# A change to a kernel

A Trainium2 kernel in raw Bass. Each change is traced through the code before it is run; then its result is given, and at the end why.

## The inputs

From the reference program:

~~~python
D_MODEL = 1024
BATCH = 1
SEQ = 512
DEPTH = 2
CHUNK = 64
Q_BLOCK = 128
N_MIXERS = 2
ATTN_HEADS = 8
ATTN_HEAD_DIM = 64
ATTN_WIDTH = ATTN_HEADS * 2 * ATTN_HEAD_DIM
ROPE_DIM = ATTN_HEAD_DIM // 4
ROPE_THETA = 500000.0
CONV_WIDTH = 3
CONV_CH = D_MODEL
D_FF = -(-8 * D_MODEL // (3 * 256)) * 256
ALPHA = (2 * DEPTH) ** 0.25
BETA = (8 * DEPTH) ** -0.25
N_ATTN_LAYERS = (DEPTH + 1) // 2
N_CONV_LAYERS = DEPTH // 2
LN_EPS = 1e-5
NEG_INF = -1e30
DEPTH_2 = 1
N_HEADS_ATTN = 8
N_KV_HEADS = 2
HEAD_DIM_ATTN = 64
ATTN_GROUP = N_HEADS_ATTN // N_KV_HEADS
WINDOW = 128
ATTN_BLOCK = WINDOW
N_REL_BUCKETS = 32
REL_MAX_DISTANCE = 128
N_HEADS_MLSTM = 4
HEAD_DIM_MLSTM = 128
MLSTM_CHUNK = 64
CONV_WIDTH_2 = 5
ATTN_Q_W = N_HEADS_ATTN * HEAD_DIM_ATTN
ATTN_KV_W = N_KV_HEADS * HEAD_DIM_ATTN
MLSTM_W = N_HEADS_MLSTM * HEAD_DIM_MLSTM
MLSTM_GATE_W = 2 * 2 * N_HEADS_MLSTM
MERGE_W = 2 * D_MODEL
D_IN_PROJ = sum(IN_SPLITS)
N_GROUPS = 4
EXPERTS_PER_GROUP = 8
TOP_K_EXPERT = 2
def setup_inputs(seed=0):
    out = dict(first_inputs(seed))
    for name, value in second_inputs(seed + 1).items():
        if name != "x":
            out[name + "_2"] = value
    return out
def setup_inputs(seed=0):
    import zlib
    import numpy as np
    out = dict(_drawn_inputs(seed))
    spreads = {}
    factors = {'attn_lambda_q2': 5.712,
     'attn_subln_g': 2.909,
     'norm1_g_2': 3.376,
     'attn_q_gain_2': 6.664,
     'attn_k_gain_2': 7.375,
     'attn_sink_2': 8.0,
     'mlstm_conv_b_2': 18.733,
     'mlstm_out_gain_2': 4.933,
     'merge_b_2': 7.072,
     'norm2_g_2': 2.704,
     'b_router_group_2': 3.343,
     'b_router_expert_2': 3.149}
    for name, (base, spread) in spreads.items():
        noise = np.random.default_rng([zlib.crc32(name.encode()), seed]).standard_normal(out[name].shape)
        drawn = base * np.exp(spread * noise) if base else spread * noise
        out[name] = __import__('jax').numpy.asarray(drawn.astype(out[name].dtype))
    for name, factor in factors.items():
        out[name] = (out[name] * factor).astype(out[name].dtype)
    return out
~~~

## The kernel

This version passes the check below. Parts that the changes do not touch are left out, as marked.

~~~python
import math
from contextlib import ExitStack, contextmanager
import numpy as np
import concourse.bass as bass
from concourse import mybir
F32 = mybir.dt.float32
F32R = mybir.dt.float32r
I32 = mybir.dt.int32
U32 = mybir.dt.uint32
ALU = mybir.AluOpType
ACT = mybir.ActivationFunctionType
AX_X = mybir.AxisListType.X
P = 128
SEQ = 512
TILES = SEQ // P
D = 1024
DC = D // P
BANKF = 512
HEADS = 8
DH = 64
# ... lines 21 to 30 left out
DH2 = 64
KVH = 2
GROUP = HEADS // KVH
NREL = 2 * P + 2 * P
BUCKETS = 32
MH = 4
TAPS = 5
PADT = TAPS // 2
QW, KVW, MW = 512, 128, 512
# ... lines 40 to 49 left out
HALFB = P // 2
MORE = 16
UNITS = EXPERTS + MORE
PAIRS = UNITS // 2
SLOTS = 12
ROUND = 8388608.0
# ... lines 56 to 61 stand in the diff
    def add(self, k=1):
        self.n += k
        return self.now
    @property
    def now(self):
        return self.start + self.n
    def mod(self, m):
        return (self.first + self.n) % m
@contextmanager
def turns(eng, n, per):
    if isinstance(n, int) and n < 1:
        return
    first = {c: c.now for c in per}
    with eng.Fori(0, n) as i:
# ... lines 76 to 78 left out
        for c, k in per.items():
            assert c.n == k, (c.sem, c.n, k)
    for c, k in per.items():
        c.start, c.n, c.first = first[c] + n * k, 0, first[c] + n * k
def groups(eng, n, per, body):
    if n >= 2:
        with turns(eng, n // 2, {c: 2 * k for c, k in per.items()}) as i:
            body(i * 2)
            body(i * 2 + 1)
    if n % 2:
        body(n - 1)
def build(nc, A, out):
    ctx = ExitStack()
    with ctx:
        base = (nc.sbuf_base + 63) // 64 * 64
        at = [base]
        def place(name, shape, dt, where=at):
            size = int(np.prod(shape[1:])) * 4
            t = nc.alloc_sbuf_tensor_at(name, shape, dt, offset=where[0])
            where[0] += (size + 31) // 32 * 32
            return t
        def sem(name):
            return ctx.enter_context(nc.semaphore(name))
        wraw = place("wraw", [P, RING, 2, BANKF], F32)
        whi = place("whi", [P, RING, 2, BANKF], F32R)
        wlo = place("wlo", [P, RING, 2, BANKF], F32R)
        xhi = place("xhi", [P, DC, SEQ], F32R)
        xlo = place("xlo", [P, DC, SEQ], F32R)
# ... lines 107 to 109 left out
        ident = place("ident", [P, P], F32)
# ... lines 111 to 113 left out
        nmax = place("nmax", [P, 2, 2], F32)
        lsum = place("lsum", [P, 2, 2], F32)
        rsum = place("rsum", [P, 2, 2], F32)
# ... lines 117 to 142 left out
        ad = [arena]
        q2T = place("q2T", [P, HEADS // 2, SEQ], F32, ad)
        k2T = place("k2T", [P, KVH, SEQ], F32, ad)
        v2 = place("v2", [P, TILES, KVW], F32, ad)
        qkm = place("qkm", [P, 2 * MH, SEQ], F32, ad)
        vm = place("vm", [P, TILES * MH, P + 1], F32, ad)
# ... lines 149 to 154 stand in the diff
        ds2 = place("ds2", [P, 64], F32, ad)
        vecs = place("vecs", [P, 96], F32, ad)
        at2 = [ad[0]]
        relb = place("relb", [P, HEADS, 3 * P], F32, at2)
        am = [ad[0]]
        wt = place("wt", [P, 2, SEQ], F32, am)
        hacc = place("hacc", [P, TILES, MH, P], F32, am)
        ag = [tail]
        qn = place("qn", [P, TILES, BANKF], F32, ag)
        sq2 = place("sq2", [P, TILES, BANKF], F32, ag)
        ag = [tail]
        gwraw = place("gwraw", [P, DC, 16], F32, [tail + 16384])
        gwhi = place("gwhi", [P, DC, 4, 32], F32R, [tail + 16384 + 512])
        gwlo = place("gwlo", [P, DC, 4, 32], F32R, [tail + 16384 + 512 + 4096])
# ... lines 169 to 176 stand in the diff
        assert au[0] <= tail
        ar = [ad[0]]
        rwraw = place("rwraw", [P, DC, ROUTE], F32, ar)
        rwhi = place("rwhi", [P, DC, ROUTE], F32R, ar)
        rwlo = place("rwlo", [P, DC, ROUTE], F32R, ar)
# ... lines 182 to 221 left out
        before = gb[:, 1, 384:512]
# ... lines 223 to 228 left out
        relrows = nc.dram_tensor("relrows", [HEADS, P * NREL], F32, kind="Internal").ap()
        y2d = nc.dram_tensor("y2d", [TOP * SEQ, D], F32, kind="Internal").ap()
        x2d = nc.dram_tensor("x2d", [SEQ, D], F32, kind="Internal").ap()
        ps = ctx.enter_context(nc.psum_tensor("ps", [P, 8, BANKF], F32))
# ... lines 233 to 235 left out
        w_used = sem("w_used")
        acc_free = sem("acc_free")
# ... lines 238 to 240 left out
        xn_ready = sem("xn_ready")
# ... lines 242 to 276 left out
        rel_stored = sem("rel_stored")
        relb_in = sem("relb_in")
# ... lines 279 to 281 left out
        gw_split = sem("gw_split")
        n2_ms = sem("n2_ms")
        n2_sd = sem("n2_sd")
        n2_done = sem("n2_done")
        n2_turned = sem("n2_turned")
        gate_full = sem("gate_full")
        gate_arg = sem("gate_arg")
# ... lines 289 to 294 stand in the diff
        c2_full = sem("c2_full")
        c2_max = sem("c2_max")
        c2_exp = sem("c2_exp")
        c2_prob = sem("c2_prob")
        c2_turned = sem("c2_turned")
        c2_keptT = sem("c2_keptT")
        c2_out = sem("c2_out")
        ya_hi = sem("ya_hi")
        ya_lo = sem("ya_lo")
        cols_full = sem("cols_full")
        cols_kept = sem("cols_kept")
# ... lines 306 to 310 left out
        sw_ready = sem("sw_ready")
        num_full = sem("num_full")
        num_kept = sem("num_kept")
# ... lines 314 to 350 left out
        def sc2(k, w):
            return scr[:, 0, (k % 2) * 512:(k % 2) * 512 + w]
        def pT2(k, w):
            return scr[:, 1, (k % 2) * 512:(k % 2) * 512 + w]
# ... lines 355 to 361 left out
        def _(sp):
            pair = [0]
            loads = [Count(w_loaded[s]) for s in range(RING)]
            hi, lo = Count(w_hi), Count(w_lo)
# ... lines 366 to 376 left out
            def moe_loads(sp):
                wx = A["l_expert"]
                sp.wait_ge(w_used, pair[0])
                def load_experts(ea, eb, i=None):
                    for s in range(SLOTS):
                        if i is not None:
                            sp.wait_ge(m_used, i * SLOTS + (s + 1))
                        src = wx[bass.ds(eb if s % 2 else ea, 1), s // 2, :, :].rearrange("e p n -> p (e n)")
                        sp.dma_start(wexp[s][:, :], src).then_inc(m_loaded[s], 16)
                load_experts(0, 1)
                for t in range(TILES):
                    sp.wait_ge(xn_ready, 16 + t + 1)
                    sp.dma_start(x2d[t * P:(t + 1) * P, :], scr[:, t % 2, :]).then_inc(x2_stored[t % 2], 16)
                sp.wait_ge(routed, 1)
# ... lines 391 to 395 left out
                sp.wait_ge(y_stored, more * 16 + 32)
                for t in range(TILES):
                    for k in range(TOP):
                        sp.dma_start(wexp[2 * t + k][:, 0:D], y2d[k * SEQ + t * P:k * SEQ + (t + 1) * P, :]).then_inc(y_in[t], 16)
                for t in range(TILES):
                    sp.wait_ge(xn_ready, 20 + t + 1)
                    sp.dma_start(out[0, t * P:(t + 1) * P, :], hres[:, t, :]).then_inc(out_done, 16)
                sp.wait_ge(out_done, 16 * TILES)
# ... lines 404 to 411 left out
            def looped(n, parts):
                j0 = pair[0]
                with sp.Fori(0, n) as g:
                    for u in range(RING):
                        s = (j0 + u) % RING
                        sp.wait_ge(w_hi, g * RING + (j0 + u - RING + 1))
                        sp.wait_ge(w_lo, g * RING + (j0 + u - RING + 1))
                        for dst, src in parts(g, u, s):
                            sp.dma_start(dst, src).then_inc(w_loaded[s], 16)
                pair[0] += n * RING
            def ffn_stream(layer):
# ... lines 423 to 426 left out
                looped(FC // 2, lambda g, u, s: [(wraw[:, s, :, part * H:(part + 1) * H], w[:, 2 * u:2 * u + 2, bass.ds(g * H, H)])
                                                 for part, w in enumerate((wg, wu))])
                rows_stream(wd, FC)
            ffn_stream(0)
            wc = A["conv_w_in"][0].rearrange("(k p) (three n) -> p k three n", p=P, three=3)
            looped(DC, lambda g, u, s: [(wraw[:, s, :, part * P:(part + 1) * P], wc[:, 2 * u:2 * u + 2, part, bass.ds(g * P, P)])
                                        for part in range(3)])
            rows_stream(A["conv_w_out"][0].rearrange("(k p) n -> p k n", p=P), DC)
            ffn_stream(1)
            w2 = A["w_in_2"][0].rearrange("(k p) n -> p k n", p=P)
            def block_stream(w, c0, cols, chunks=DC):
# ... lines 438 to 443 stand in the diff
            block_stream(w2, COL_VM, MW)
            block_stream(w2, COL_OM, MW)
            looped(4, lambda g, u, s: [(wraw[:, s, :, :], w2[:, 2 * u:2 * u + 2, bass.ds(g * BANKF + COL_MG, BANKF)])])
            wba = A["w_branch_attn_2"][0].rearrange("(k p) n -> p k n", p=P)
            wbm = A["w_branch_mlstm_2"][0].rearrange("(k p) n -> p k n", p=P)
            for half in range(2):
                block_stream(wba, half * BANKF, BANKF, 4)
                block_stream(wbm, half * BANKF, BANKF, 4)
# ... lines 452 to 455 left out
        def _(act):
            loads = [Count(w_loaded[s]) for s in range(RING)]
            hi, step = Count(w_hi), Count(act_step)
            used = Count(w_used)
            xthi = Count(xt_hi)
            sd = Count(sd_ready)
            def split(cols=BANKF, dmas=1, slot=None):
                s = hi.mod(RING)
                act.wait_ge(w_loaded[s], loads[s].add(16 * dmas))
                if hi.first + hi.n >= RING:
                    act.wait_ge(w_used, hi.now - (RING - 1))
                act.copy(whi[:, s, :, 0:cols], wraw[:, s, :, 0:cols]).then_inc(w_hi, 1)
                hi.add()
            def xt_split(t):
                act.wait_ge(xt_full, xthi.now + 1)
# ... lines 471 to 473 left out
            def roots(t):
                t_ = t
                act.wait_ge(ms_ready, sd.now + 1)
# ... lines 477 to 519 left out
            for k in range(U1 + 4):
                if k < U1:
# ... lines 522 to 526 left out
                    for c in range(2):
                        act.activation(prob[:, u % 2, c, 0:nk], ps[:, 2 * (u % 2) + c, 0:nk], ACT.Exp,
                                       bias=nmax[:, u % 2, c:c + 1],
# ... lines 530 to 562 left out
            def product_groups(n, dmas, cols, take, keep, next_split):
                per = {c: RING for c in (hi, used)} | {c: 1 for c in (free, kh, side)}
                per |= {c: 16 * dmas for c in loads}
                def body(g, following):
# ... lines 567 to 569 left out
                    act.wait_ge(acc_free, free.now)
                    par = free.mod(2)
                    take(par).then_inc(side_ready, 1)
                    side.add()
                    act.wait_ge(acc_free, free.add())
# ... lines 575 to 608 left out
            act.dma_start(vecs[:, :], A["l_vecs"]).then_inc(vec_in, 16)
            act.dma_start(cut[:, :, :], A["c_cut"]).then_inc(vec_in, 16)
            n2s = Count(n2_sd)
            def root2(cols):
                act.wait_ge(n2_ms, n2s.now + 1)
                act.activation(ds2[:, 0:cols], ds2[:, 0:cols], ACT.Sqrt).then_inc(n2_sd, 1)
                n2s.add()
            for _ in range(RING):
                split(cols=2 * KVW)
            root2(32)
# ... lines 619 to 666 stand in the diff
                    act.activation(sc2(k, w), sc2(k, w), ACT.Exp, bias=nmax[:, 0, k % 2:k % 2 + 1],
# ... lines 668 to 689 stand in the diff
                    t0, t1 = ((si + 1) * P, SEQ) if d == 0 else (0, si * P)
                    if n >= 2:
                        act.wait_ge(sw_ready, n - 1)
                    a = acol[:, si, 64 * d + h:64 * d + h + 1]
                    dia = slice(si * P, (si + 1) * P)
                    if t1 > t0:
                        act.activation(wt[:, n % 2, t0:t1], ps[:, 4, t0:t1], ACT.Exp, bias=a).then_inc(wt_part, 1)
                    act.activation(wt[:, n % 2, dia], ps[:, 5, dia], ACT.Exp, bias=a).then_inc(wt_ready, 1)
            act.wait_ge(hm_ms, 1)
            act.activation(ds2[:, 0:16], ds2[:, 0:16], ACT.Sqrt).then_inc(hm_sd, 1)
            act.wait_ge(hm_gain, 1)
            act.copy(xhi[:, 4:8, :], scr4).then_inc(ym_hi, 1)
            for half in range(2):
                for _ in range(RING):
                    split()
                act.wait_ge(u_sum, half + 1)
                act.copy(uhi[:, 4 * half:4 * half + 4, :], mgs[:, 4 * half:4 * half + 4, :]).then_inc(u_hi, 1)
# ... lines 707 to 716 left out
            def keep_tokens(n):
                act.wait_ge(xg_turned, n + 1)
                act.copy(mx[:, :, :].rearrange("p (b c) n -> p b (c n)", b=2), ps[:, 4:6, :]).then_inc(mx_ready, 1)
            def gate(n):
# ... lines 721 to 723 left out
                act.activation(gsil[:, :], ps[:, 0, :], ACT.Silu).then_inc(g_silu, 1)
# ... lines 725 to 731 left out
        def _(pool):
            lo = Count(w_lo)
            def split(cols=BANKF, slot=None):
                s = lo.mod(RING)
                pool.wait_ge(w_hi, lo.now + 1)
                pool.tensor_tensor(wlo[:, s, :, 0:cols], wraw[:, s, :, 0:cols],
                                   whi[:, s, :, 0:cols].bitcast(F32), ALU.subtract).then_inc(w_lo, 1)
                lo.add()
            def splits(n, cols=BANKF):
                with turns(pool, n // RING, {lo: RING}):
                    for _ in range(RING):
                        split(cols)
                for _ in range(n % RING):
                    split(cols)
# ... lines 746 to 749 left out
            splits(FC // 2 * 4 + FC)
            splits(4)
            pool.wait_ge(gw_in, 16)
            pool.wait_ge(xn_ready, 4 * 4)
            pool.memset(gwhi[:, :, :, :].bitcast(F32), 0.0).then_inc(pool_step, 1)
            pool.memset(gwlo[:, :, :, :].bitcast(F32), 0.0).then_inc(pool_step, 1)
            pool.wait_ge(pool_step, 2)
            g4 = gwraw[:, :, :].rearrange("p k (q h) -> p k q h", h=4)
            pool.tensor_copy(gwhi[:, :, :, 0:4], g4).then_inc(pool_step, 1)
# ... lines 759 to 771 stand in the diff
            pool.tensor_copy(rwhi[:, :, :], rwraw[:, :, :]).then_inc(pool_step, 1)
            pool.wait_ge(pool_step, 4)
            pool.tensor_tensor(rwlo[:, :, :], rwraw[:, :, :], rwhi[:, :, :].bitcast(F32), ALU.subtract).then_inc(rw_split, 1)
            pool.wait_ge(w_lo, lo.now)
            pool.wait_ge(w_used, lo.now)
# ... lines 777 to 786 left out
            steps = Count(idx_now)
            def column(m, n):
                if steps.n or not isinstance(n, int):
                    pool.wait_ge(idx_now, steps.now)
                pool.tensor_copy(nowi[:, m, 0:1], idx[:, m, bass.ds(n, 1)]).then_inc(idx_now, 1)
                pool.wait_ge(idx_now, steps.add())
                pool.tensor_tensor(mark[:, :], ident[:, 0:1], ident[:, 0:1], ALU.mult).then_inc(idx_now, 1)
# ... lines 794 to 813 left out
        def _(dve):
            step = Count(dve_step)
            used, free, tfull = Count(w_used), Count(acc_free), Count(tile_full)
            ms, xn, xtlo = Count(ms_ready), Count(xn_ready), Count(xt_lo)
            gbs = Count(gb_in)
            def run(ins, count=step):
                ins.then_inc(count.sem, 1)
                dve.wait_ge(count.sem, count.add())
# ... lines 822 to 951 left out
            def product_groups(n, make, low):
                def body(g):
                    par = free.mod(2)
# ... lines 955 to 974 left out
            def gated(g, par):
                run(dve.tensor_tensor(upad[:, 2:2 + SEQ], scr[:, 0, 0:SEQ], ps[:, 4 * par + 1, :], ALU.mult))
                y = scr[:, 0, SEQ:2 * SEQ]
                tap = lambda k: cw[:, k, bass.ds(g, 1)]
# ... lines 979 to 990 left out
            def rms_tile(t, gain, base):
# ... lines 992 to 996 left out
                dve.wait_ge(sd_ready, ms.now)
# ... lines 998 to 1007 left out
            def head_norm(v, s, n, cols):
                run(dve.tensor_tensor(s, v, v, ALU.mult))
                run(dve.tensor_reduce(ds2[:, 0:n], s, AX_X, ALU.add))
                run(dve.tensor_scalar(ds2[:, 0:n], ds2[:, 0:n], 1.0 / DH2, RMS_EPS, ALU.mult, ALU.add), n2m)
                dve.wait_ge(n2_sd, n2m.now)
# ... lines 1013 to 1048 stand in the diff
                run(dve.scalar_tensor_tensor(R_(3, i), R_(0, f), 0.0, R_(2, f), ALU.min, ALU.subtract))
                run(dve.tensor_tensor_scan(rev(R_(4, i)), rev(R_(3, i)), rev(R_(5, i)), 0.0, ALU.add, ALU.add))
                run(dve.tensor_tensor(arow[i, :], R_(0, i), R_(4, i), ALU.subtract))
# ... lines 1052 to 1113 stand in the diff
                h, d = divmod(u, 2)
                if d == 0:
                    dve.wait_ge(st_full, h + 1)
                for si in range(TILES):
                    n = u * TILES + si
                    t0, t1 = (si * P, SEQ) if d == 0 else (0, (si + 1) * P)
# ... lines 1120 to 1160 left out
            for half in range(2):
                ga_, gm_ = mgs[:, 4 * half:4 * half + 4, :], mgs[:, 8 + 4 * half:12 + 4 * half, :]
                for g in (ga_, gm_):
                    par = free.mod(2)
# ... lines 1165 to 1298 left out
        def _(pe):
# ... lines 1300 to 1302 left out
            def pair_ready(ahead=0):
                pe.wait_ge(w_lo, pair.now + 1 + ahead)
            def three(dst, ahi, alo, bhi, blo, start, stop):
                pe.matmul(dst, ahi, bhi, start=start, stop=False)
                pe.matmul(dst, ahi, blo, start=False, stop=False)
                return pe.matmul(dst, alo, bhi, start=False, stop=stop)
# ... lines 1309 to 1326 left out
            def feature_group(banks, chunks=DC, first=0):
                par = free.mod(2)
                if free.first + free.n >= 2:
                    pe.wait_ge(acc_free, free.now - 1)
                for u in range(chunks // 2):
                    pair_ready()
                    s = pair.mod(RING)
                    for c in range(2):
                        k = 2 * u + c
                        for b in range(banks):
                            f = slice(b * P, (b + 1) * P)
                            mm = three(ps[:, 4 * par + b, :], whi[:, s, c, f], wlo[:, s, c, f],
                                       xhi[:, first + k, :], xlo[:, first + k, :], k == 0, k == chunks - 1)
                    mm.then_inc(w_used, 1)
                    pair.add()
                free.add()
# ... lines 1343 to 1353 left out
            def row_sums(ahi, alo, chunks):
                steps = [(k, half) for k in range(0, chunks, 2) for half in range(2)]
                body, last = steps[:-RING], steps[-RING:]
                for n, (k0, half) in enumerate(body):
                    pair_ready()
                    s = pair.mod(RING)
                    for c in range(2):
                        for t in range(TILES):
                            tok = slice(t * P, (t + 1) * P)
# ... lines 1363 to 1366 left out
                for t in range(TILES):
                    tok = slice(t * P, (t + 1) * P)
# ... lines 1369 to 1406 left out
            def scores(u):
# ... lines 1408 to 1411 left out
                for c in range(2):
                    part = slice(c * DH, (c + 1) * DH)
# ... lines 1414 to 1440 left out
            pe.wait_ge(o_kept, U1)
# ... lines 1442 to 1451 left out
            pe.wait_ge(acc_free, free.now)
# ... lines 1453 to 1456 left out
            ffn(normed)
            def token_cols(cols):
                if free.first + free.n >= 2:
                    pe.wait_ge(acc_free, free.now - 1)
                token_group(cols)
# ... lines 1462 to 1530 stand in the diff
                if d == 0:
                    if u:
                        pe.wait_ge(sw_ready, u * TILES)
                    for si in range(TILES):
                        mm = pe.matmul(ps[:, si, :], qkm[:, MH + h, si * P:(si + 1) * P], qkm[:, h, :], start=True, stop=True)
# ... lines 1536 to 1546 left out
                pe.wait_ge(sw_ready, (u + 1) * TILES)
                if u:
                    pe.wait_ge(num_kept, u)
                for t in range(TILES):
                    ss = range(t + 1) if d == 0 else range(t, TILES)
                    for si in ss:
                        mm = pe.matmul(ps[:, 6 + t // 2, (t % 2) * 129:(t % 2) * 129 + 129], scr4[:, si, t * P:(t + 1) * P],
                                       vm[:, si * MH + h, :], start=(si == ss[0]), stop=(si == ss[-1]))
                mm.then_inc(num_full, 1)
            pe.wait_ge(hm_done, 1)
            for h in range(MH):
# ... lines 1558 to 1563 stand in the diff
                    feature_group(4, 4, 4 * branch)
            pe.wait_ge(acc_free, free.now)
            pe.wait_ge(u_lo, 2)
            row_sums(uhi, ulo, DC)
            turn_normed(normed)
            pe.wait_ge(rw_split, 1)
            for t in range(TILES):
                tok = slice(t * P, (t + 1) * P)
# ... lines 1572 to 1597 left out
            def hidden(n):
# ... lines 1599 to 1601 left out
                for quad in range(2):
                    for bank in range(2):
                        s = 4 * quad + 2 * bank
                        for half in range(2):
                            pe.wait_ge(m_loaded[s + half], n * 16 + 16)
# ... lines 1607 to 1638 left out
V_QG, V_KG, V_GATE = 0, 1, 2
V_SINK = 3
V_CONVB = 11
V_OG = 19
V_MERGE = 23
V_CONV = 39
def buckets():
    rel = np.arange(NREL) - (2 * P - 1)
    half, exact = BUCKETS // 2, BUCKETS // 4
# ... lines 1648 to 1674 left out
        np.repeat(a.astype(np.float32).reshape(TILES, P, 1, HALF), 8, axis=2).transpose(1, 0, 2, 3))
# ... lines 1676 to 1683 left out
def layout(v):
# ... lines 1685 to 1688 left out
    vec[:, V_QG] = np.tile(v["attn_q_gain_2"][0], 2)
# ... lines 1690 to 1719 left out
~~~

## The check

Each version is built for the chip and then run in the instruction-level simulator with its race detector on. The run must end, and the outputs must be finite and agree with the reference within bounds. A version can fail by a data race, a semaphore race, a deadlock, NaN or inf, wrong values, a read of memory that it has not written, or a refusal by the build. The simulator fills memory that was never written with NaN and refuses most reads of bytes that still belong to an earlier tile. The race detector takes semaphore waits and drains, with what follows from them, as order. Queue order serves between TensorE's matmuls and transposes, except in the row-tile case below; on another engine it does not order a compute instruction's write after an earlier compute instruction's read, whatever the distance. It also counts as data races, when nothing orders them, two engines on one PSUM bank and 32-partition quadrant, reads included; two matmuls from different row tiles of one tiling mode into one bank and quadrant; and two Pool instructions in which different Q7 cores both read or both write the same 16 partitions, the cores being counted from each operand's start partition. A wait on an engine's compute instruction covers its earlier compute instructions. Most reads of SBUF or PSUM bytes last written under another tensor's name are refused, padding included.

## Change 1, to the kernel above

~~~diff
--- before.py
+++ after.py
@@ -56,6 +56,19 @@
 HUGE = 3e38
 RING = 4
 U1 = TILES * HEADS
+PARTS = (5, 4, 5, 4, 5, 4, 5)
+KM, VM, OM, MG = 0, 1, 2, 3
+def schedule():
+    steps = []
+    for g, n in enumerate(PARTS):
+        counts = (2, 2, 1, 2, 1) if n == 5 else (2, 2, 2, 2)
+        u = 0
+        for c in counts:
+            steps.append([(g, (u + i) // 2, (u + i) % 2) for i in range(c)])
+            u += c
+    return steps
+STEPS = schedule()
+ENDED = {sum(PARTS[:g + 1]): g for g in range(len(PARTS))}
 class Count:
     def __init__(self, sem):
         self.sem, self.start, self.n, self.first = sem, 0, 0, 0
@@ -149,6 +162,7 @@
         som = place("som", [P, TILES, MW], F32, ad)
         tail = ad[0]
         mgs = place("mgs", [P, 2 * DC, SEQ], F32, ad)
+        ad[0] += 128
         negM = place("negM", [P, SEQ], F32, ad)
         acol = place("acol", [P, TILES, 68], F32, ad)
         enm = place("enm", [P, TILES, 68], F32, ad)
@@ -169,8 +183,8 @@
         rows = place("rows", [P, 6, SEQ], F32, [tail])
         nmrow = place("nmrow", [P, SEQ], F32, [tail + 12288])
         arow = place("arow", [P, SEQ], F32, [tail + 14336])
-        cpad = place("cpad", [P, MH, SEQ + 2 * PADT], F32, [tail])
-        cacc = place("cacc", [P, 2, SEQ], F32, [tail + 16384 + 9216])
+        cpad = [place(f"cpad{m}", [P, MH, SEQ + 2 * PADT], F32, [tail + 16384 + m * 8256]) for m in range(2)]
+        assert tail + 16384 + 2 * 8256 <= tail + 32768 + 128
         au = [arena]
         uhi = place("uhi", [P, DC, SEQ], F32R, au)
         ulo = place("ulo", [P, DC, SEQ], F32R, au)
@@ -289,6 +303,10 @@
         gate_exp = sem("gate_exp")
         gate_ln = sem("gate_ln")
         gate_rows = sem("gate_rows")
+        q2_kept = sem("q2_kept")
+        qm_kept = sem("qm_kept")
+        bank_free = sem("bank_free")
+        ya_kept = sem("ya_kept")
         conv_done = sem("conv_done")
         conv_silu = sem("conv_silu")
         vm_kept = sem("vm_kept")
@@ -438,6 +456,11 @@
                 for k in range(0, chunks, 2):
                     load(lambda s: [(wraw[:, s, :, 0:cols], w[:, k:k + 2, c0:c0 + cols])])
             block_stream(w2, COL_Q, QW)
+            sp.wait_ge(rel_stored, 16)
+            sp.wait_ge(xn_ready, 16)
+            for h in range(HEADS):
+                src = relrows[h, P - 1:P - 1 + P * (NREL - 1)].rearrange("(q c) -> q c", c=NREL - 1)[:, 0:3 * P]
+                sp.dma_start(relb[:, h, :], src).then_inc(relb_in, 16)
             block_stream(w2, COL_K, 2 * KVW)
             block_stream(w2, COL_QM, MW)
             block_stream(w2, COL_QM + MW, MW)
@@ -619,48 +642,44 @@
             for _ in range(RING):
                 split()
             root2(8)
+            for _ in range(RING - 1):
+                split()
             for d in range(2):
                 f = slice(64 * d + 32, 64 * d + 36)
                 act.wait_ge(gate_arg, d + 1)
                 act.activation(rows[f, 1, :], rows[f, 1, :], ACT.Exp).then_inc(gate_exp, 1)
+            for d in range(2):
+                f = slice(64 * d + 32, 64 * d + 36)
                 act.wait_ge(gate_exp, d + 1)
                 act.activation(rows[f, 2, :], rows[f, 1, :], ACT.Ln, bias=1.0).then_inc(gate_ln, 1)
             act.wait_ge(vec_in, 32)
-            for m in range(2):
-                for _ in range(RING):
-                    split()
-                for c in range(MH):
-                    n = m * MH + c
-                    act.wait_ge(conv_done, n + 1)
-                    act.activation(qkm[:, n, :], cacc[:, n % 2, :], ACT.Silu, bias=vecs[:, V_CONVB + n:V_CONVB + n + 1]).then_inc(conv_silu, 1)
-            for _ in range(RING):
-                split()
-            for _ in range(RING):
-                split()
-            used.add(4 * 6)
-            free.add(6)
-            act.wait_ge(w_used, used.now)
-            par = free.mod(2)
-            act.wait_ge(acc_free, free.now)
-            act.activation(som[:, :, :], ps[:, 4 * par:4 * par + 4, :], ACT.Sigmoid).then_inc(acc_free, 1)
-            free.add()
-            def merge_gates(g, following):
-                for _ in range(RING):
-                    following()
-                act.wait_ge(w_used, used.add(RING))
-                par = free.mod(2)
+            used.add(4 * 3)
+            first = used.now
+            left = [4 * len(PARTS) - (RING - 1)]
+            def side_kept(g):
+                act.wait_ge(w_used, first + 4 * (g + 1))
                 for b in range(4):
-                    ins = act.activation(mgs[:, bass.ds(g * 4 + b, 1), :].rearrange("p c n -> p (c n)"), ps[:, 4 * par + b, :],
-                                         ACT.Sigmoid, bias=vecs[:, bass.ds(g * 4 + (V_MERGE + b), 1)])
-                ins.then_inc(acc_free, 1)
-                free.add()
-            groups(act, 3, {hi: RING, used: RING, free: 1} | {c: 16 for c in loads}, lambda g: merge_gates(g, lambda: split()))
-            merge_gates(3, lambda: split())
-            for k in range(4 * HEADS + 2):
-                if k < 4 * HEADS:
+                    if g == OM:
+                        ins = act.activation(som[:, b, :], ps[:, 4 + b, :], ACT.Sigmoid)
+                    else:
+                        n = 4 * (g - MG) + b
+                        ins = act.activation(mgs[:, n, :], ps[:, 4 + b, :], ACT.Sigmoid, bias=vecs[:, V_MERGE + n:V_MERGE + n + 1])
+                    ins.then_inc(bank_free, 1)
+            def keep_probs(j):
+                n, h = divmod(j, HEADS)
+                w = (min(n + 2, TILES) - max(n - 1, 0)) * P
+                act.wait_ge(c2_turned, j + 1)
+                if j >= 2:
+                    act.wait_ge(c2_out, j - 1)
+                act.copy(pT2(j, w), ps[:, 2, 0:w]).then_inc(c2_keptT, 1)
+            for k in range(U1 + 2):
+                if ENDED.get(k, VM) >= OM:
+                    side_kept(ENDED[k])
+                if 1 <= k <= U1:
+                    keep_probs(k - 1)
+                if k < U1:
                     n, h = divmod(k, HEADS)
-                    lo_, hi_ = max(n - 1, 0), min(n + 2, TILES)
-                    w = (hi_ - lo_) * P
+                    w = (min(n + 2, TILES) - max(n - 1, 0)) * P
                     act.wait_ge(c2_max, k + 1)
                     if k >= 2:
                         act.wait_ge(c2_prob, k - 1)
@@ -668,22 +687,26 @@
                                    accum_out=lsum[:, 0, k % 2:k % 2 + 1]).then_inc(c2_exp, 1)
                     act.activation(lsum[:, 1, k % 2:k % 2 + 1], vecs[:, V_SINK + h:V_SINK + h + 1], ACT.Exp,
                                    bias=nmax[:, 0, k % 2:k % 2 + 1]).then_inc(c2_exp, 1)
-                if 1 <= k <= 4 * HEADS:
-                    j = k - 1
-                    n, h = divmod(j, HEADS)
-                    w = (min(n + 2, TILES) - max(n - 1, 0)) * P
-                    act.wait_ge(c2_turned, j + 1)
-                    if j >= 2:
-                        act.wait_ge(c2_out, j - 1)
-                    act.copy(pT2(j, w), ps[:, 2 + j % 2, 0:w]).then_inc(c2_keptT, 1)
+                    for _ in range(1 if k == 0 else sum(c for _, _, c in STEPS[k - 1])):
+                        if left[0]:
+                            left[0] -= 1
+                            split()
+                if 10 <= k < 14:
+                    for n in range(2 * (k - 10), 2 * (k - 10) + 2):
+                        act.wait_ge(conv_done, n + 1)
+                        act.activation(qkm[:, n, :], qkm[:, n, :], ACT.Silu, bias=vecs[:, V_CONVB + n:V_CONVB + n + 1]).then_inc(conv_silu, 1)
                 if k >= 2 and k % HEADS == 1:
-                        n = (k - 2) // HEADS
-                        act.wait_ge(c2_out, k - 1)
-                        act.copy(xhi[:, 0:4, n * P:(n + 1) * P], ps[:, 4 + n % 2, :].rearrange("p (c n) -> p c n", n=P)).then_inc(ya_hi, 1)
+                    n = (k - 2) // HEADS
+                    act.wait_ge(c2_out, k - 1)
+                    act.copy(q2T[:, :, n * P:(n + 1) * P], ps[:, 3, :].rearrange("p (c n) -> p c n", n=P)).then_inc(ya_kept, 1)
+            used.add(4 * len(PARTS))
             act.wait_ge(cols_kept, 2)
             act.activation(enm[:, :, :], enm[:, :, :], ACT.Exp).then_inc(enm_ready, 1)
             for u in range(2 * MH):
                 h, d = divmod(u, 2)
+                if u == 4:
+                    for _ in range(RING):
+                        split()
                 act.wait_ge(mrow_full, u + 1)
                 for si in range(TILES):
                     n = u * TILES + si
@@ -759,13 +782,13 @@
             pool.wait_ge(pool_step, 3)
             pool.tensor_tensor(gwlo[:, :, :, 0:4], g4, gwhi[:, :, :, 0:4].bitcast(F32), ALU.subtract).then_inc(gw_split, 1)
             splits(4, 2 * KVW)
-            splits(4 * 4)
-            splits(4 * 4)
-            pool.wait_ge(rel_stored, 16)
+            splits(4 * 8)
+            pool.wait_ge(w_used, lo.now)
+            pool.wait_ge(ya_kept, TILES)
+            pool.tensor_copy(xhi[:, 0:4, :], q2T[:, :, :]).then_inc(ya_hi, 1)
+            pool.wait_ge(ya_hi, 1)
+            pool.tensor_tensor(xlo[:, 0:4, :], q2T[:, :, :], xhi[:, 0:4, :].bitcast(F32), ALU.subtract).then_inc(ya_lo, 1)
             splits(4)
-            for h in range(HEADS):
-                src = relrows[h, P - 1:P - 1 + P * (NREL - 1)].rearrange("(q c) -> q c", c=NREL - 1)[:, 0:3 * P]
-                pool.dma_start(relb[:, h, :], src).then_inc(relb_in, 16)
             splits(4)
             splits(8)
             pool.wait_ge(route_in, 48)
@@ -1013,36 +1036,41 @@
                 run(dve.reciprocal(ds2[:, 0:n], ds2[:, 0:n]))
                 return ds2[:, 0:n].unsqueeze(2).to_broadcast([P, n, DH2])
             dve.wait_ge(w_used, used.add(4))
-            run(dve.tensor_copy(qn[:, :, :], ps[:, 0:4, :]))
+            run(dve.tensor_copy(qn[:, :, :], ps[:, 0:4, :]), free)
             q3 = qn[:, :, :].rearrange("p t (h e) -> p (t h) e", e=DH2)
             s3 = sq2[:, :, :].rearrange("p t (h e) -> p (t h) e", e=DH2)
             b3 = head_norm(q3, s3, 32, QW)
             run(dve.tensor_tensor(q3, q3, b3, ALU.mult), n2d)
-            dve.wait_ge(n2_turned, 1)
-            run(dve.tensor_scalar(q2T[:, :, :], ps[:, 0:4, :], vecs[:, V_QG:V_QG + 1], DH2 ** -0.5, ALU.mult, ALU.mult), free)
             dve.wait_ge(w_used, used.add(4))
             k3 = sq2[:, 0, :].rearrange("p (t e) -> p t e", e=KVW)
-            run(dve.tensor_copy(v2[:, :, :], ps[:, 4:8, KVW:2 * KVW]))
             run(dve.tensor_copy(k3, ps[:, 4:8, 0:KVW]))
+            run(dve.tensor_copy(v2[:, :, :], ps[:, 4:8, KVW:2 * KVW]), free)
             kh3 = sq2[:, 0, :].rearrange("p (g e) -> p g e", e=DH2)
             b3 = head_norm(kh3, sq2[:, 1, :].rearrange("p (g e) -> p g e", e=DH2), 8, KVW)
-            kd = qn[:, :, :].rearrange("p a b -> p (a b)")[:, 0:4 * 256].rearrange("p (g c e) -> p g c e", c=2, e=DH2)
+            kd = sq2[:, 2:4, :].rearrange("p a b -> p (a b)").rearrange("p (g c e) -> p g c e", c=2, e=DH2)
             run(dve.tensor_tensor(kd[:, :, 0, :], kh3, b3, ALU.mult))
             run(dve.tensor_tensor(kd[:, :, 1, :], kh3, b3, ALU.mult), n2d)
+            qk_ = Count(q2_kept)
+            dve.wait_ge(n2_turned, 1)
+            run(dve.tensor_scalar(q2T[:, :, :], ps[:, 4:8, :], vecs[:, V_QG:V_QG + 1], DH2 ** -0.5, ALU.mult, ALU.mult), qk_)
             dve.wait_ge(n2_turned, 2)
-            run(dve.tensor_scalar(k2T[:, :, :], ps[:, 4:6, :], vecs[:, V_KG:V_KG + 1], None, ALU.mult), free)
+            run(dve.tensor_scalar(k2T[:, :, :], ps[:, 4:6, :], vecs[:, V_KG:V_KG + 1], None, ALU.mult), qk_)
             dve.wait_ge(gate_full, 1)
             ga, gr = Count(gate_arg), Count(gate_rows)
             R_ = lambda n, sl: rows[sl, n, :]
-            run(dve.tensor_scalar(rows[:, 0, :], ps[:, 0, :], vecs[:, V_GATE:V_GATE + 1], None, ALU.add), free)
+            run(dve.tensor_scalar(rows[:, 0, :], ps[:, 6, :], vecs[:, V_GATE:V_GATE + 1], None, ALU.add), qk_)
+            for d in range(2):
+                f = slice(64 * d + 32, 64 * d + 36)
+                run(dve.scalar_tensor_tensor(R_(1, f), R_(0, f), -1.0, R_(0, f), ALU.mult, ALU.min), ga)
             run(dve.memset(rows[:, 5, :], 0.0))
             run(dve.memset(arow[:, :], 0.0))
             run(dve.memset(nmrow[:, :], 0.0))
             run(dve.memset(negM[:, :], 0.0))
-            for d in range(2):
-                f = slice(64 * d + 32, 64 * d + 36)
-                run(dve.scalar_tensor_tensor(R_(1, f), R_(0, f), -1.0, R_(0, f), ALU.mult, ALU.min), ga)
-            for d in range(2):
+            for m in range(2):
+                run(dve.memset(cpad[m][:, :, 0:PADT], 0.0))
+                run(dve.memset(cpad[m][:, :, PADT + SEQ:2 * PADT + SEQ], 0.0))
+            run(dve.memset(vm[:, :, P:P + 1], 1.0))
+            def gate_scan(d):
                 f, i = slice(64 * d + 32, 64 * d + 36), slice(64 * d, 64 * d + 4)
                 rev = (lambda a: a) if d == 0 else (lambda a: a[:, ::-1])
                 dve.wait_ge(gate_ln, d + 1)
@@ -1052,62 +1080,53 @@
                 run(dve.tensor_tensor_scan(rev(R_(3, i)), rev(arow[i, :]), rev(arow[i, :]), 0.0, ALU.max, ALU.max))
                 run(dve.tensor_scalar(negM[i, :], R_(3, i), -1.0, None, ALU.mult))
                 run(dve.tensor_tensor(nmrow[i, :], negM[i, :], R_(4, i), ALU.subtract), gr)
-            ck = Count(cols_kept)
-            dve.wait_ge(cols_full, 1)
-            run(dve.tensor_copy(acol[:, :, :], ps[:, 0, 0:4 * 68].rearrange("p (t c) -> p t c", c=68)), ck)
-            run(dve.tensor_copy(enm[:, :, :], ps[:, 1, 0:4 * 68].rearrange("p (t c) -> p t c", c=68)), ck)
-            cv = Count(conv_done)
-            run(dve.memset(cpad[:, :, 0:PADT], 0.0))
-            run(dve.memset(cpad[:, :, PADT + SEQ:2 * PADT + SEQ], 0.0))
-            for m in range(2):
-                par = free.mod(2)
-                dve.wait_ge(w_used, used.add(4))
-                run(dve.tensor_copy(cpad[:, :, PADT:PADT + SEQ], ps[:, 4 * par:4 * par + 4, :]), free)
-                for c in range(MH):
-                    n = m * MH + c
-                    y = cacc[:, n % 2, :]
-                    tap = lambda k: vecs[:, V_CONV + n * TAPS + k:V_CONV + n * TAPS + k + 1]
-                    if n >= 2:
-                        dve.wait_ge(conv_silu, n - 1)
-                    run(dve.tensor_scalar(y, cpad[:, c, 0:SEQ], tap(0), None, ALU.mult))
-                    for k in range(1, TAPS):
-                        run(dve.scalar_tensor_tensor(y, cpad[:, c, k:k + SEQ], tap(k), y, ALU.mult, ALU.add), cv if k == TAPS - 1 else step)
-            run(dve.memset(vm[:, :, P:P + 1], 1.0))
-            par = free.mod(2)
+            ck, cv, bf, qmk = Count(cols_kept), Count(conv_done), Count(bank_free), Count(qm_kept)
+            def conv(n):
+                m, c = divmod(n, MH)
+                y = qkm[:, n, :]
+                tap = lambda k: vecs[:, V_CONV + n * TAPS + k:V_CONV + n * TAPS + k + 1]
+                run(dve.tensor_scalar(y, cpad[m][:, c, 0:SEQ], tap(0), None, ALU.mult))
+                for k in range(1, TAPS):
+                    run(dve.scalar_tensor_tensor(y, cpad[m][:, c, k:k + SEQ], tap(k), y, ALU.mult, ALU.add), cv if k == TAPS - 1 else step)
             dve.wait_ge(w_used, used.add(4))
-            run(dve.tensor_copy(vm[:, :, 0:P], ps[:, 4 * par:4 * par + 4, :].rearrange("p t (h e) -> p (t h) e", e=P)), free)
-            used.add(4 + 16)
-            free.add(1 + 4)
+            for b in range(MH):
+                run(dve.tensor_copy(cpad[0][:, b, PADT:PADT + SEQ], ps[:, b, :]), qmk)
+            first = used.now
             mx2, pr2 = Count(c2_max), Count(c2_prob)
-            yl = Count(ya_lo)
             dve.wait_ge(relb_in, 16 * HEADS)
-            for k in range(4 * HEADS + 2):
-                if k < 4 * HEADS:
-                    n, h = divmod(k, HEADS)
-                    lo_, hi_ = max(n - 1, 0), min(n + 2, TILES)
-                    w = (hi_ - lo_) * P
-                    j0 = (lo_ - n + 1) * P
-                    dve.wait_ge(c2_full, k + 1)
-                    if k >= 2:
-                        dve.wait_ge(c2_turned, k - 1)
-                    run(dve.tensor_tensor_reduce(sc2(k, w), ps[:, k % 2, 0:w], relb[:, h, j0:j0 + w], 1.0,
-                                                 vecs[:, V_SINK + h:V_SINK + h + 1], ALU.add, ALU.max, ds2[:, 32 + k % 2:33 + k % 2]))
-                    run(dve.tensor_scalar(nmax[:, 0, k % 2:k % 2 + 1], ds2[:, 32 + k % 2:33 + k % 2], -1.0, None, ALU.mult), mx2)
-                if 1 <= k <= 4 * HEADS:
-                    j = k - 1
-                    n, h = divmod(j, HEADS)
-                    w = (min(n + 2, TILES) - max(n - 1, 0)) * P
-                    dve.wait_ge(c2_exp, 2 * j + 2)
-                    q = slice(j % 2, j % 2 + 1)
-                    run(dve.tensor_tensor(rsum[:, 0, q], lsum[:, 0, q], lsum[:, 1, q], ALU.add))
-                    run(dve.reciprocal(rsum[:, 1, q], rsum[:, 0, q]))
-                    run(dve.tensor_scalar(sc2(j, w), sc2(j, w), rsum[:, 1, q], None, ALU.mult), pr2)
-                if k >= 2 and k % HEADS == 1:
-                        n = (k - 2) // HEADS
-                        dve.wait_ge(ya_hi, n + 1)
-                        tok = slice(n * P, (n + 1) * P)
-                        run(dve.tensor_tensor(xlo[:, 0:4, tok], ps[:, 4 + n % 2, :].rearrange("p (c n) -> p c n", n=P),
-                                              xhi[:, 0:4, tok].bitcast(F32), ALU.subtract), yl)
+            for k in range(U1):
+                n, h = divmod(k, HEADS)
+                lo_, hi_ = max(n - 1, 0), min(n + 2, TILES)
+                w = (hi_ - lo_) * P
+                j0 = (lo_ - n + 1) * P
+                q = slice(k % 2, k % 2 + 1)
+                if ENDED.get(k) == KM:
+                    dve.wait_ge(w_used, first + 4)
+                    for b in range(MH):
+                        run(dve.tensor_copy(cpad[1][:, b, PADT:PADT + SEQ], ps[:, 4 + b, :]), bf)
+                if ENDED.get(k) == VM:
+                    dve.wait_ge(w_used, first + 8)
+                    for b in range(TILES):
+                        run(dve.tensor_copy(vm[:, MH * b:MH * (b + 1), 0:P], ps[:, 4 + b, :].rearrange("p (h e) -> p h e", e=P)), bf)
+                    dve.wait_ge(cols_full, 1)
+                    run(dve.tensor_copy(acol[:, :, :], ps[:, 4, 0:4 * 68].rearrange("p (t c) -> p t c", c=68)), ck)
+                    run(dve.tensor_copy(enm[:, :, :], ps[:, 5, 0:4 * 68].rearrange("p (t c) -> p t c", c=68)), ck)
+                dve.wait_ge(c2_full, k + 1)
+                if k >= 2:
+                    dve.wait_ge(c2_turned, k - 1)
+                run(dve.tensor_tensor_reduce(sc2(k, w), ps[:, k % 2, 0:w], relb[:, h, j0:j0 + w], 1.0,
+                                             vecs[:, V_SINK + h:V_SINK + h + 1], ALU.add, ALU.max, ds2[:, 32 + k % 2:33 + k % 2]))
+                run(dve.tensor_scalar(nmax[:, 0, q], ds2[:, 32 + k % 2:33 + k % 2], -1.0, None, ALU.mult), mx2)
+                if k < 2:
+                    gate_scan(k)
+                elif k < 10:
+                    conv(k - 2)
+                dve.wait_ge(c2_exp, 2 * k + 2)
+                run(dve.tensor_tensor(rsum[:, 0, q], lsum[:, 0, q], lsum[:, 1, q], ALU.add))
+                run(dve.reciprocal(rsum[:, 1, q], rsum[:, 0, q]))
+                run(dve.tensor_scalar(sc2(k, w), sc2(k, w), rsum[:, 1, q], None, ALU.mult), pr2)
+            used.add(4 * len(PARTS))
+            swc, nk_ = Count(sw_ready), Count(num_kept)
             swc, nk_ = Count(sw_ready), Count(num_kept)
             parts = 0
             for u in range(2 * MH):
@@ -1462,69 +1481,99 @@
                 free.add()
             token_cols(QW)
             token_cols(2 * KVW)
+            def part(g, u, c, banks, token=False):
+                if c == 0:
+                    pair_ready()
+                s, k = pair.mod(RING), 2 * u + c
+                for b in range(4):
+                    if g is not None and k == 0:
+                        if g > 0:
+                            pe.wait_ge(bank_free, 4 * (g - 1) + b + 1)
+                        if g == OM and b < 2:
+                            pe.wait_ge(cols_kept, b + 1)
+                    f = slice(b * P, (b + 1) * P)
+                    if token:
+                        mm = three(ps[:, banks + b, :], xhi[:, k, f], xlo[:, k, f], whi[:, s, c, :], wlo[:, s, c, :], k == 0, k == DC - 1)
+                    else:
+                        mm = three(ps[:, banks + b, :], whi[:, s, c, f], wlo[:, s, c, f], xhi[:, k, :], xlo[:, k, :], k == 0, k == DC - 1)
+                if c == 1:
+                    mm.then_inc(w_used, 1)
+                    pair.add()
+            pe.wait_ge(acc_free, free.now - 1)
+            for u in range(2):
+                part(None, u, 0, 0)
+                part(None, u, 1, 0)
+            pe.wait_ge(acc_free, free.now)
             pe.wait_ge(n2_done, 1)
             for c in range(4):
                 for t in range(TILES):
-                    mm = pe.transpose(ps[:, c, t * P:(t + 1) * P], qn[:, t, c * P:(c + 1) * P], ident[:, :])
+                    mm = pe.transpose(ps[:, 4 + c, t * P:(t + 1) * P], qn[:, t, c * P:(c + 1) * P], ident[:, :])
             mm.then_inc(n2_turned, 1)
-            pe.wait_ge(gw_split, 1)
-            pe.wait_ge(acc_free, free.now - 1)
-            for k in range(DC):
-                mm = three(ps[:, 0, :], gwhi[:, k, :, :].rearrange("p q h -> p (q h)"), gwlo[:, k, :, :].rearrange("p q h -> p (q h)"),
-                           xhi[:, k, :], xlo[:, k, :], k == 0, k == DC - 1)
-            mm.then_inc(gate_full, 1)
-            free.add()
-            kd = qn[:, :, :].rearrange("p a b -> p (a b)")
+            part(None, 2, 0, 0)
+            part(None, 2, 1, 0)
+            kd = sq2[:, 2:4, :].rearrange("p a b -> p (a b)")
             pe.wait_ge(n2_done, 2)
+            pe.wait_ge(q2_kept, 1)
             for v in range(KVH):
                 for t in range(TILES):
                     mm = pe.transpose(ps[:, 4 + v, t * P:(t + 1) * P], kd[:, (t * KVH + v) * P:(t * KVH + v + 1) * P], ident[:, :])
             mm.then_inc(n2_turned, 1)
-            pe.wait_ge(acc_free, free.now)
-            pe.wait_ge(gate_rows, 2)
-            for n, src in enumerate((arow, nmrow)):
-                for t in range(TILES):
-                    mm = pe.transpose(ps[:, n, t * 68:(t + 1) * 68], src[0:68, t * P:(t + 1) * P], ident[0:68, 0:68])
-            mm.then_inc(cols_full, 1)
-            pe.wait_ge(cols_kept, 2)
-            feature_group(4)
-            feature_group(4)
-            token_cols(MW)
-            token_cols(MW)
-            groups(pe, 4, {pair: RING, free: 1}, lambda g: feature_group(4))
-            pe.wait_ge(acc_free, free.now)
-            for k in range(4 * HEADS + 2):
-                if k < 4 * HEADS:
+            pe.wait_ge(gw_split, 1)
+            for k in range(DC):
+                mm = three(ps[:, 6, :], gwhi[:, k, :, :].rearrange("p q h -> p (q h)"), gwlo[:, k, :, :].rearrange("p q h -> p (q h)"),
+                           xhi[:, k, :], xlo[:, k, :], k == 0, k == DC - 1)
+            mm.then_inc(gate_full, 1)
+            part(None, 3, 0, 0)
+            part(None, 3, 1, 0)
+            pe.wait_ge(q2_kept, 3)
+            for k in range(U1 + 2):
+                if k < U1:
                     n, h = divmod(k, HEADS)
                     lo_, hi_ = max(n - 1, 0), min(n + 2, TILES)
-                    part = slice((h % 2) * DH2, (h % 2 + 1) * DH2)
+                    half = slice((h % 2) * DH2, (h % 2 + 1) * DH2)
                     if k >= 2:
                         pe.wait_ge(c2_max, k - 1)
-                    pe.matmul(ps[:, k % 2, 0:(hi_ - lo_) * P], q2T[part, h // 2, n * P:(n + 1) * P],
-                              k2T[part, h // GROUP, lo_ * P:hi_ * P], start=True, stop=True).then_inc(c2_full, 1)
-                if 1 <= k <= 4 * HEADS:
+                    else:
+                        pe.wait_ge(qm_kept, k + 1)
+                    pe.matmul(ps[:, k % 2, 0:(hi_ - lo_) * P], q2T[half, h // 2, n * P:(n + 1) * P],
+                              k2T[half, h // GROUP, lo_ * P:hi_ * P], start=True, stop=True).then_inc(c2_full, 1)
+                if 1 <= k <= U1:
                     j = k - 1
                     n, h = divmod(j, HEADS)
                     lo_, hi_ = max(n - 1, 0), min(n + 2, TILES)
                     pe.wait_ge(c2_prob, j + 1)
-                    if j >= 2:
-                        pe.wait_ge(c2_keptT, j - 1)
+                    if j >= 1:
+                        pe.wait_ge(c2_keptT, j)
+                    else:
+                        pe.wait_ge(qm_kept, MH)
                     for m in range(hi_ - lo_):
-                        mm = pe.transpose(ps[:, 2 + j % 2, m * P:(m + 1) * P], sc2(j, (m + 1) * P)[:, m * P:(m + 1) * P], ident[:, :])
+                        mm = pe.transpose(ps[:, 2, m * P:(m + 1) * P], sc2(j, (m + 1) * P)[:, m * P:(m + 1) * P], ident[:, :])
                     mm.then_inc(c2_turned, 1)
                 if k >= 2:
                     j = k - 2
                     n, h = divmod(j, HEADS)
                     lo_, hi_ = max(n - 1, 0), min(n + 2, TILES)
                     pe.wait_ge(c2_keptT, j + 1)
-                    if h == 0 and n >= 2:
-                        pe.wait_ge(ya_lo, n - 1)
+                    if h == 0 and n >= 1:
+                        pe.wait_ge(ya_kept, n)
                     for m in range(hi_ - lo_):
-                        mm = pe.matmul(ps[(h % 2) * DH2:(h % 2 + 1) * DH2, 4 + n % 2, (h // 2) * P:(h // 2 + 1) * P],
+                        mm = pe.matmul(ps[(h % 2) * DH2:(h % 2 + 1) * DH2, 3, (h // 2) * P:(h // 2 + 1) * P],
                                        v2[:, lo_ + m, (h // GROUP) * DH2:(h // GROUP + 1) * DH2],
                                        pT2(j, (m + 1) * P)[:, m * P:(m + 1) * P], start=(m == 0), stop=(lo_ + m == hi_ - 1))
                     mm.then_inc(c2_out, 1)
-            pe.wait_ge(ya_lo, TILES)
+                if ENDED.get(k) == VM:
+                    pe.wait_ge(gate_rows, 2)
+                    for n, src in enumerate((arow, nmrow)):
+                        pe.wait_ge(bank_free, 4 * VM + n + 1)
+                        for t in range(TILES):
+                            mm = pe.transpose(ps[:, 4 + n, t * 68:(t + 1) * 68], src[0:68, t * P:(t + 1) * P], ident[0:68, 0:68])
+                    mm.then_inc(cols_full, 1)
+                if k < U1:
+                    for g, u, c in STEPS[k]:
+                        part(g, u, c, 4, token=g in (VM, OM))
+            pe.wait_ge(ya_kept, TILES)
+            pe.wait_ge(bank_free, 4 * len(PARTS))
+            pe.wait_ge(conv_silu, 2 * MH)
             pe.wait_ge(conv_silu, 2 * MH)
             for u in range(2 * MH):
                 h, d = divmod(u, 2)
@@ -1558,6 +1607,7 @@
                 for t in range(TILES):
                     mm = pe.transpose(ps[:, h, t * P:(t + 1) * P], hacc[:, t, h, :], ident[:, :])
             mm.then_inc(hm_turned, 1)
+            pe.wait_ge(ya_lo, 1)
             pe.wait_ge(ym_lo, 1)
             for half in range(2):
                 for branch in range(2):
~~~

### Trace

1. Hunks in order.
 - PARTS, STEPS and ENDED are added.
 - 128 bytes of gap follow `mgs`. `cpad` becomes two buffers at `tail + 16384`, and `cacc` goes.
 - Semaphores `q2_kept`, `qm_kept`, `bank_free` and `ya_kept` are added.
 - The `relb` loads move from Pool to SP.
 - ACT: splits, conv Silu, gates and attention go into one loop, with attention output written to `q2T`.
 - Pool: 32 splits, then `xhi`/`xlo[0:4]` from `q2T`.
 - DVE: `kd` moves to `sq2[2:4]`; scan, conv and copies move into the loop.
 - PE: `part` interleaves projections in banks 4-7 with attention in banks 0-3. A `ya_lo` wait is added later.

2. Schedule. The PARTS sum is 32 = U1. For n=5, counts 2,2,1,2,1 give u=0..7; for n=4, 2,2,2,2 also give eight. Group ends are 5, 9, 14, 18, 23, 27, 32. Each group closes four pairs, 28 in all, matching KM, VM, OM and four MG blocks.

3. ACT splits. After K come four QM splits and three KM splits, then `left` = 28-3 = 25. Iteration 0 gives one; iterations 1..31 offer the completed pairs of STEPS[0..30], which is 27. 28 ≥ 25, so all are issued. The old code ran one block ahead into `wba`; that block is now split at `u == 4`, so the total is unchanged. Pool has `splits(4*8)` = 32 for QM through MG, then 16 for the branches. At iteration k ACT is at most four pairs past those PE completed in STEPS[k-1], exactly what `w_used, hi.now - (RING - 1)` allows. The three early KM splits need QM pairs 0..2, and PE runs pair 2 before `n2_done, 2`. No cycle.

4. Q/K prologue. DVE frees Q banks 0-3 after copying to `qn`, and PE waits `acc_free, free.now - 1` before QM goes there. K banks 4-7 are freed after both `k3` and `v2` copies; `acc_free, free.now` precedes the q transposes in 4-7. K transposes wait `q2_kept, 1`. The gate matmul uses bank 6, free by that same wait, and loop parts wait `q2_kept, 3`. DVE produces `n2_done` 2 before waiting `n2_turned, 1`, and PE issues the q turn before needing it, so both run on.

5. Does `kd` collide with live data? 8 groups × 2 × 64 = 1024 floats fill `sq2[2:4]`; the squares of k use `sq2[1]` and k itself `sq2[0]`. `rows`, `nmrow` and `arow` overlay these bytes, but the first write there follows `n2_turned, 2` and `gate_full, 1`. Closed.

6. `cpad`: one is 4×516×4 = 8256 bytes. Two end at tail+32896 = 32768+128, exactly the gap, so `negM` is untouched. `cpad[0]` overlays `gwraw/gwhi/gwlo`; the memsets follow `gate_full`, so the PE reads and Pool's split are over. Pads are memset and centres copied before the convs read them: QM before the loop, KM at k=5, and conv(4) first at k=6.

7. `mgs` also overlays rows, arow, nmrow and both `cpad`. Its first write is by ACT at k=18. DVE's scans end at k=1, its convs at k=9; PE's transposes of arow/nmrow are at k=9. ACT at 18 has passed `c2_max` 18 and waits `w_used, first + 16`, both later than those reads. `cpad[1]`'s bytes are written only at k=27 and 32. No race.

8. Attention, k=0: scores into bank 0 wait `qm_kept, 1`; k=1 into bank 1 waits 2. The first transpose into bank 2 waits `qm_kept, MH` = 4, which also clears bank 3. Middle k=12: transpose j=11 waits `c2_keptT, 11`, ACT's copy of j=10 from the single bank 2. ACT does `keep_probs(10)` in iteration 11, after `c2_turned` 11 from PE iteration 11. Sound. Row halves alternate with k, so each row tile has its own score bank. Column halves in bank 3 lie in different quadrants, and each group there is finished before the next `start`.

9. Bank 3 is single: PE at k=10 (h=0, n=1) waits `ya_kept, 1`. ACT gives that at the end of iteration 9 after `c2_out, 8`. Before it, ACT needs `c2_max` 10, and DVE at k=9 first waits `cols_full, 1`. Is that a cycle? PE at k=9 needs `c2_max` 8, `c2_prob` 9 and `c2_keptT` 8, all from iterations up to 8, then `gate_rows, 2` and `bank_free` 5 and 6. DVE gives the latter two before its `cols_full` wait. PE signals, DVE goes on, and ACT reaches its copy. No deadlock. Last: k=33 waits `c2_out, 32`, giving `ya_kept` 4.

10. ACT overwrites `q2T[:, :, n*P:(n+1)*P]`. Scores of block n are earlier PE instructions than the `c2_out` it waits for; scores of n+1 read other columns. Closed.

11. `bank_free`: DVE adds 4 (KM) and 4 (VM), ACT 4 per later group, total 28. ACT's first add follows `w_used` for OM, whose start waited for 8, so the two incrementers are ordered. Bank 4 receives `arow` columns only after 5, bank 5 after 6; OM then waits `cols_kept` 1 and 2. MG's last group starts at k=27 with thresholds 21..24, given by ACT's `side_kept(5)` at its own k=27, which needs only PE's STEPS[26].

12. Conv: DVE conv(n) runs at k=n+2, ending at k=9; ACT's Silu pairs run at k=10..13, in place in `qkm`, after `conv_done`. PE reads `qkm` after `conv_silu, 8`. The doubled wait and doubled `swc, nk_` line repeat without effect.

13. Pool's `xhi[0:4]` write waits `w_used, lo.now`, covering every projection and, being earlier on PE, the gate matmul. It waits `ya_kept, 4` for `q2T`, and `ya_hi, 1` before reading `xhi` back. PE waits `ya_lo, 1` before the branch products. `uhi`, overlaying `q2T`, is written only after `u_sum`, behind those products.

14. Counts. `acc_free` loses nine increments, and PE and DVE both lose nine adds, so parity flips for both alike. Branch group one now lands in banks 0-3, where `hm_turned` data stood; `ym_lo, 1` comes after their evacuation. ACT's `free` omits Q and K; no printed later ACT line uses it. `used` totals 40 on ACT (12+28) and DVE (12+28), as before.

15. `relb` on SP: it waits `rel_stored, 16` and `xn_ready, 16`, so the region's former work is behind the norm. DVE waits 16×8. Where `rel_stored` is raised is left out. `wt`, overlaying `relb`, is written after `c2_max` 32, past the last `relb` read. SBUF growth is 128 bytes, and the total cannot be formed. `som` and `mgs` reach DVE through PE's `bank_free, 28` and then `st_full`.

16. Weighing: no fault is found. The riskiest new accesses are the k=9 handoff in banks 4 and 5, closed by `pe.wait_ge(bank_free, 4 * VM + n + 1)` and `cols_kept`, and `cpad` under `mgs`, closed by the `w_used` wait in `side_kept`. The residual risk lies in left-out lines: the `rel_stored` producer and any later ACT use of `free`. The forecast is a pass.

Verdict before the run: it passes the check (chance of passing: 83 in 100).

### Result

The version passed the check. It also gave the right result on a Trainium2 chip.

## Why change 1 passed

A near version deadlocked:

~~~text
DeadlockException: Deadlock detected!
simulate(): machine quiescent with 52 timeline(s) still parked — deadlock:
  core 0 I-11078: parked on SemWait { wait: SyncWait { sync_type: semaphore, id: 105, ant_name: Some("w_lo"), wait_mode: sem_ge_imm, wait_value: Some(257), wait_reg: None }, receive_overhead_ns: 29 }
  core 0 I-11097: 
~~~

From that version to this one:

~~~diff
--- before.py
+++ after.py
@@ -705,4 +705,7 @@
             for u in range(2 * MH):
                 h, d = divmod(u, 2)
+                if u == 4:
+                    for _ in range(RING):
+                        split()
                 act.wait_ge(mrow_full, u + 1)
                 for si in range(TILES):
~~~

The easiest thing to break was the count of weight splits on ACT. The old code made 36 from the QM block on: 4, then 8, 8 and 16, covering QM to MG (eight blocks of 4) plus one block ahead for the branches. The new code makes 4 + 3 + 25 = 32. The printed lines `if u == 4: for _ in range(RING): split()` add the missing 4, so the total is 36 again and the unchanged later lines still match.

The near version lacks exactly those lines. ACT is then four `w_hi` increments short for good. Pool's `split` waits `w_hi, lo.now + 1` before each `w_lo` increment, so `w_lo` also ends four short. PE's `pair_ready` waits on `w_lo`, and the message shows a wait parked at `w_lo` 257. That this is PE's wait is likely, since the message names no engine. The four missing pairs are probably the last of the output product; some of the ACT splits there are left out. The deciding rule comes from the code: SP, ACT, Pool and PE must handle the same number of ring pairs.

The placement is safe too: the four splits refill the ring after PE has used the last MG pairs, which PE finishes before the mLSTM loop. Other placements: not run.

The trace in hindsight. The forecast was right. Step 3 decided it: it counted 3 + 25 KM-to-MG splits and named the `u == 4` block as the one that keeps the total; 36 before and after confirms it. Step 7 is false in "written only at k=27 and 32": `cpad[1]` starts at tail + 24640, while `mgs` chunks 8 to 11 end at tail + 24576, so only chunks 12 to 15, written at k=32, reach it. Its conclusion of no race stands. Step 3 is also false in giving Pool's last 16 splits to the branches: the four branch streams of two pairs take 8, and the output product takes the other 8. The total is unaffected. Step 15 leaned on the left-out producer of `rel_stored`, and step 14 on later ACT uses of `free`; the pass settles both doubts for the simulator.

To carry over. When a change redistributes the splits of a shared weight ring over a new loop, add up each engine's splits from one fixed point to the end, including any block the old code ran ahead, and compare with the loads and the consumer's pairs.
